# A change to a kernel

A Trainium2 kernel in raw Bass for eight cores. Each change is traced through the code before it is run; then its result is given, and at the end why.

## The inputs

From the reference program:

~~~python
D_MODEL = 2048
BATCH = 4
SEQ = 2048
DEPTH = 1
HEAD_DIM = 64
N_Q_HEADS = 16
N_KV_HEADS = 2
GQA_GROUP = N_Q_HEADS // N_KV_HEADS
ATTN_WIDTH = N_Q_HEADS * HEAD_DIM
KV_WIDTH = N_KV_HEADS * HEAD_DIM
WINDOW = 128
BLOCK = 128
MIX_WIDTH = D_MODEL
CONV_WIDTH = MIX_WIDTH - ATTN_WIDTH
CONV_KERNEL = 31
IN_WIDTH = ATTN_WIDTH + 2 * KV_WIDTH + 2 * CONV_WIDTH
D_FF = 5632
LN_EPS = 1e-5
DEEPNORM_ALPHA = (2.0 * DEPTH) ** 0.25
DEEPNORM_BETA = (8.0 * DEPTH) ** -0.25
ATTN_SCALE = 1.0 / math.sqrt(HEAD_DIM)
def setup_inputs(seed: int = 0) -> dict:
    key = jax.random.key(seed)
    ks = jax.random.split(key, 24)
    L = DEPTH
    nrm = lambda k, shape, s: jax.random.normal(k, shape, jnp.float32) * s
    gain = lambda k, n: 1.0 + nrm(k, (L, n), 0.02)
    return {
        "x": nrm(ks[0], (BATCH, SEQ, D_MODEL), 1.0),
        "ffn1_w_gate": nrm(ks[1], (L, D_MODEL, D_FF), D_MODEL ** -0.5),
        "ffn1_w_up": nrm(ks[2], (L, D_MODEL, D_FF), D_MODEL ** -0.5),
        "ffn1_w_down": nrm(ks[3], (L, D_FF, D_MODEL), D_FF ** -0.5 * DEEPNORM_BETA),
        "ln1_g": gain(ks[4], D_MODEL),
        "ln1_b": nrm(ks[5], (L, D_MODEL), 0.02),
        "w_in": nrm(ks[6], (L, D_MODEL, IN_WIDTH), D_MODEL ** -0.5),
        "b_in": nrm(ks[7], (L, IN_WIDTH), 0.02),
        "attn_sinks": nrm(ks[8], (L, N_Q_HEADS), 0.5),
        "conv_dw_w": nrm(ks[9], (L, CONV_KERNEL, CONV_WIDTH), CONV_KERNEL ** -0.5),
        "conv_dw_b": nrm(ks[10], (L, CONV_WIDTH), 0.02),
        "conv_ln_g": gain(ks[11], CONV_WIDTH),
        "conv_ln_b": nrm(ks[12], (L, CONV_WIDTH), 0.02),
        "w_out": nrm(ks[13], (L, MIX_WIDTH, D_MODEL), MIX_WIDTH ** -0.5 * DEEPNORM_BETA),
        "b_out": nrm(ks[14], (L, D_MODEL), 0.02),
        "ln2_g": gain(ks[15], D_MODEL),
        "ln2_b": nrm(ks[16], (L, D_MODEL), 0.02),
        "ffn2_w_gate": nrm(ks[17], (L, D_MODEL, D_FF), D_MODEL ** -0.5),
        "ffn2_w_up": nrm(ks[18], (L, D_MODEL, D_FF), D_MODEL ** -0.5),
        "ffn2_w_down": nrm(ks[19], (L, D_FF, D_MODEL), D_FF ** -0.5 * DEEPNORM_BETA),
        "ln3_g": gain(ks[20], D_MODEL),
        "ln3_b": nrm(ks[21], (L, D_MODEL), 0.02),
    }
~~~

## The kernel

This version passes the check below. Parts that the changes do not touch are left out, as marked.

~~~python
from contextlib import ExitStack
import numpy as np
import concourse.bass as bass
import concourse.mybir as mybir
from concourse.bass_utils import run_bass_kernel_spmd
F32 = mybir.dt.float32
BF16 = mybir.dt.bfloat16
AF = mybir.ActivationFunctionType
ALU = mybir.AluOpType
AX = mybir.AxisListType
D = 2048
DFF = 5632
NFC = DFF // 128
KC = D // 128
T = 1152
TOWN = 1024
ALPHA = 2.0 ** 0.25
EPS = 1e-5
EPSA = EPS / ALPHA ** 2
NEG = -30000.0
FB = 11
NFB = NFC // FB
NW = 8
G3 = [(0, 384), (384, 384), (768, 384)]
G2 = [(128, 512), (640, 512)]
GQ = [(128, 256), (384, 384), (768, 384)]
GV = [(96, 352), (448, 352), (800, 352)]
TILES = {1: list(range(9)), 2: list(range(1, 9))}
C_LN1G, C_LN1B, C_LN2G, C_LN2B = 0, 16, 32, 48
C_BIN = 64
C_CW = 90
C_CB = 346
C_CLG = 354
C_CLB = 362
C_SINK = 370
C_FLAG = 386
NCOL = 387
D_NSINK, D_HBG, D_EPS, D_EPSA = 0, 16, 24, 25
NCOL2 = 26
V_G1, V_B1, V_BO, V_G2, V_B2, V_G3, V_B3 = range(7)
NB = 32
NTG = 8
HS = 4 * (NTG - 1) + 1024
SA, SB, PO, PT = 4, 5, 6, 7
class Mem:
    def __init__(self, nc, stack):
        self.nc = nc
        self.stack = stack
        self.sems = {}
    def sb(self, name, shape, dt):
        return self.stack.enter_context(self.nc.sbuf_tensor(name, shape, dt))
    def sem(self, name):
        if name not in self.sems:
            self.sems[name] = self.stack.enter_context(self.nc.semaphore(name))
        return self.sems[name]
def rs(i):
    return (i + 8) % 9
def places(order):
    return {key: i for i, key in enumerate(order)}
def ffn_groups(f):
    return G3 if f == 1 else G2
def pair_order(f):
    if f == 1:
        first = [(0, 0), (1, 0), (0, 1), (1, 1), (2, 0), (2, 1), (0, 2), (1, 2), (2, 2)]
        nfirst = 3
    else:
        first = [(0, 0), (1, 0), (0, 1), (1, 1)]
        nfirst = 2
    ng = len(ffn_groups(f))
    out = [(0, c, g) for c, g in first]
    out += [(0, c, g) for c in range(nfirst, FB) for g in range(ng)]
    return out + [(fb, c, g) for fb in range(1, NFB) for c in range(FB) for g in range(ng)]
def down_order(f, fb):
    if fb < NFB - 1:
        return [(dq, i) for dq in range(4) for i in TILES[f]]
    if f == 1:
        return [(dq, i) for dq in range(2) for i in TILES[f]] + [(dq, i) for i in TILES[f] for dq in (2, 3)]
    return [(dq, i) for i in TILES[f] for dq in range(4)]
def kvq_order():
    return [(u, g) for g in range(3) for u in range(6)] + [(u, g) for u in range(6, 10) for g in range(3)]
PAIRS = {f: pair_order(f) for f in (1, 2)}
PAIR_AT = {f: places(PAIRS[f]) for f in (1, 2)}
DOWN = {(f, fb): down_order(f, fb) for f in (1, 2) for fb in range(NFB)}
DOWN_AT = {key: places(DOWN[key]) for key in DOWN}
OUT = [(dq, i) for dq in range(4) for i in TILES[2]]
OUT_BANK = [4, 5, 6, 7, 2, 3, 0, 1] + [j % 4 for j in range(8, 32)]
OUT_FREE = [0] * 8 + [max(q for q in range(j) if OUT_BANK[q] == OUT_BANK[j]) + 1 for j in range(8, 32)]
KVQ = kvq_order()
KVQ_AT = places(KVQ)
def mix_order():
    out = []
    for cc in range(8):
        for gi in range(3):
            out.append(("in", cc, gi))
            if gi == 1 and cc > 0:
                out.append(("conv", cc - 1, 0))
    return out + [("conv", 7, 0)]
MIX = mix_order()
MIX_AT = places(MIX)
PARKED = [5, 6, 7, 8]
AFF1 = PARKED + [1, 2, 3, 4]
LAG = 2
def n_down(f, fb):
    return fb * 4 * len(TILES[f])
def last_bank(pos):
    return 4 + pos if pos < 2 else (pos - 2) % 4
def down_slot(f, it):
    if f == 1 and it == 15:
        return 2, 1
    if f == 2 and it >= 14:
        return it - 12, 1
    return it % 2, it // 2 + 1
N_GU = 2 * NFC
W_KVQ = N_GU
W_CONV = W_KVQ + 10
W_OUT = W_CONV + 16
W_F2 = W_OUT + 16
N_W = W_F2 + N_GU
def w_done(w):
    if w < N_GU or w >= W_F2:
        f, v = (1, w) if w < N_GU else (2, w - W_F2)
        fb, c = divmod(v // 2, FB)
        at = PAIR_AT[f][(fb, c, len(ffn_groups(f)) - 1)]
        return ("pe_gate%d" if v % 2 == 0 else "pe_up%d") % f, at + 1
    if w < W_CONV:
        return "pe_kvq", KVQ_AT[(w - W_KVQ, 2)] + 1
    if w < W_OUT:
        v = w - W_CONV
        return ("pe_ca" if v % 2 == 0 else "pe_cg"), (v // 2 + 1) * 3
    return "pe_out", 8 * ((w - W_OUT) // 4 + 1)
def w_wait(e, m, w):
    e.wait_ge(m.sem("w%d" % (w % NW)), 16 * (w // NW + 1))
def pe_unit(e, m, w, out, src, signal):
    for k in range(KC):
        mm = e.matmul(out, m.wring[:, w % NW, k, :], src(k), start=(k == 0), stop=(k == KC - 1))
    mm.then_inc(signal, 1)
def pe_tiles_normal(e, m, ln, n):
    e.wait_ge(m.sem("act_xb" + ln), 8 * n)
    e.wait_ge(m.sem("dve_xb" + ln), 8 * n)
def pe_turn(e, m, ln, n):
    if ln == "1" and n == 0:
        e.wait_ge(m.sem("idb"), 16)
    e.wait_ge(m.sem("act_tn" + ln), n + 1)
    for b in range(2):
        if n > 0:
            e.wait_ge(m.sem(("act_xb" if b == 0 else "dve_xb") + ln), 8 * n)
        for k in range(8):
            mm = e.transpose(m.psb[b][:, k * 128:(k + 1) * 128],
                             m.tn[:, n % 2, (8 * b + k) * 128:(8 * b + k + 1) * 128], m.idb[:, 0:128])
        mm.then_inc(m.sem("pe_tr" + ln), 1)
def pe_pair(e, m, f, i):
    fb, c, g = PAIRS[f][i]
    t0, n = ffn_groups(f)[g]
    wg = (0 if f == 1 else W_F2) + 2 * (fb * FB + c)
    if i >= 2:
        e.wait_ge(m.sem("dve_h%d" % f), i - 1)
    if g == 0:
        w_wait(e, m, wg)
    if f == 1 and fb == 0 and c == 0:
        for k in range(KC):
            if k % 4 == 0:
                e.wait_ge(m.sem("x%d_%d" % (g, k // 4)), 16)
            mm = e.matmul(m.ps[2 * (i % 2)][:, 0:n], m.wring[:, wg % NW, k, :], m.xb[:, k, t0:t0 + n],
                          start=(k == 0), stop=(k == KC - 1))
        mm.then_inc(m.sem("pe_gate1"), 1)
    else:
        if f == 2 and fb == 0 and c == 0:
            pe_tiles_normal(e, m, "2", 4 * (g + 1))
        pe_unit(e, m, wg, m.ps[2 * (i % 2)][:, 0:n], lambda k: m.xb[:, k, t0:t0 + n], m.sem("pe_gate%d" % f))
    if g == 0:
        w_wait(e, m, wg + 1)
    pe_unit(e, m, wg + 1, m.ps[2 * (i % 2) + 1][:, 0:n], lambda k: m.xb[:, k, t0:t0 + n], m.sem("pe_up%d" % f))
def pe_down(e, m, f, fb, dq, i, bank):
    slot = down_slot(f, fb * 4 + dq)[0]
    for c in range(FB):
        mm = e.matmul(m.ps[bank][:, :], m.hT[:, c, i * 128:(i + 1) * 128], m.dslot[slot][:, c, :],
                      start=(c == 0), stop=(c == FB - 1))
    mm.then_inc(m.sem("pe_dn%d" % f), 1)
def pe_ffn(e, m, f):
    i = 2 if f == 2 else 0
    for fb in range(NFB):
        while i < len(PAIRS[f]) and PAIRS[f][i][0] == fb:
            pe_pair(e, m, f, i)
            i += 1
        base = n_down(f, fb)
        for pos, (dq, tile) in enumerate(DOWN[(f, fb)]):
            d = base + pos
            if dq == 0:
                g = tile // 3 if f == 1 else (tile - 1) // 4
                e.wait_ge(m.sem("dve_h%d" % f), PAIR_AT[f][(fb, FB - 1, g)] + 1)
            if tile == TILES[f][0]:
                slot, times = down_slot(f, fb * 4 + dq)
                e.wait_ge(m.sem("d%d_%d" % (f, slot)), 16 * times)
            if fb < NFB - 1:
                if d >= 2:
                    e.wait_ge(m.sem("dve_r%d" % f), d - 1)
                pe_down(e, m, f, fb, dq, tile, 4 + d % 2)
            else:
                if pos == 2:
                    e.wait_ge(m.sem("dve_h%d" % f), i)
                if pos < 2:
                    e.wait_ge(m.sem("dve_r%d" % f), base)
                elif pos >= 6:
                    e.wait_ge(m.sem("dve_r%d" % f), d - 3)
                pe_down(e, m, f, fb, dq, tile, last_bank(pos))
                if f == 1 and dq == 3 and tile >= LAG:
                    pe_turn(e, m, "1", tile - LAG)
def pe_attn(e, m, it):
    t = it + 3
    if 0 <= t < NB:
        b, i = t // 8, 1 + t % 8
        if t >= 1:
            e.wait_ge(m.sem("dve_s"), 2 * t)
        for a in range(2):
            for half in range(2):
                mm = e.matmul(m.ps[SA if half == 0 else SB][:, a * 256:(a + 1) * 256],
                              m.qT[half * 64:(half + 1) * 64, 2 * b + a, (i - 1) * 128:i * 128],
                              m.kT[half * 64:(half + 1) * 64, (i - 1) * 128:(i + 1) * 128],
                              start=True, stop=True)
                if a == 1:
                    mm.then_inc(m.sem("pe_s"), 1)
    t = it + 1
    if 0 <= t < NB:
        e.wait_ge(m.sem("act_e"), t + 1)
        if t >= 1:
            e.wait_ge(m.sem("act_pT"), t)
        for p in range(4):
            for blk in range(2):
                mm = e.transpose(m.psb[1][:, (p * 2 + blk) * 128:(p * 2 + blk + 1) * 128],
                                 m.e_buf[:, t % 2, p, blk * 128:(blk + 1) * 128], m.idb[:, 0:128])
        mm.then_inc(m.sem("pe_pT"), 1)
    t = it
    if 0 <= t < NB:
        i = 1 + t % 8
        e.wait_ge(m.sem("act_pT"), t + 1)
        if t >= 1:
            e.wait_ge(m.sem("dve_ao"), t)
        if t >= 2:
            e.wait_ge(m.sem("act_ao"), t // 2)
        for p in range(4):
            for blk in range(2):
                mm = e.matmul(m.ps[PO][:, p * 64:(p + 1) * 64], m.pT[:, t % 2, p * 2 + blk, :],
                              m.vv[:, i - 1 + blk, (p // 2) * 64:(p // 2 + 1) * 64],
                              start=(blk == 0), stop=(blk == 1))
        mm.then_inc(m.sem("pe_po"), 1)
def pe_attn_tail(e, m, it):
    t = it - 1
    if 0 <= t < NB and t % 2 == 1:
        e.wait_ge(m.sem("dve_ao"), t + 1)
        for c in range(2):
            for blk in range(2):
                mm = e.transpose(m.psb[0][:, 512 + (c * 2 + blk) * 128:512 + (c * 2 + blk + 1) * 128],
                                 m.ao[:, (t // 2) % 2, blk, c * 128:(c + 1) * 128], m.idb[:, 0:128])
        mm.then_inc(m.sem("pe_ao"), 1)
def pe_mix_free(e, m, n):
    if n < 2:
        return
    kind, cc, gi = MIX[n - 2]
    if kind == "in":
        e.wait_ge(m.sem("dve_glu"), 3 * cc + gi + 1)
    else:
        e.wait_ge(m.sem("act_cv"), 4 * (cc + 1))
def pe_in(e, m, cc, gi, it):
    n = MIX_AT[("in", cc, gi)]
    t0, size = GV[gi]
    wa = W_CONV + 2 * cc
    pe_mix_free(e, m, n)
    if gi == 0:
        w_wait(e, m, wa)
    pe_unit(e, m, wa, m.ps[2 * (n % 2)][:, 0:size], lambda k: m.xb[:, k, t0:t0 + size], m.sem("pe_ca"))
    pe_attn_tail(e, m, it)
    if gi == 0:
        w_wait(e, m, wa + 1)
    pe_unit(e, m, wa + 1, m.ps[2 * (n % 2) + 1][:, 0:size], lambda k: m.xb[:, k, t0:t0 + size], m.sem("pe_cg"))
def pe_conv(e, m, cc, it):
    n = MIX_AT[("conv", cc, 0)]
    pe_mix_free(e, m, n)
    if cc < 7:
        e.wait_ge(m.sem("hs"), 64 * (cc + 1))
    e.wait_ge(m.sem("dve_dg"), cc + 1)
    hs = m.hs if cc < 7 else m.hs7
    for gi in range(2):
        if cc == 7:
            e.wait_ge(m.sem("hs7_%d" % gi), 64)
        for j in range(NTG):
            for q in range(4):
                mm = e.matmul(m.ps[2 * (n % 2) + gi][32 * q:32 * (q + 1), 0:512], m.dg[:, cc % 2, q * NTG + j, :],
                              hs[:, q, 4 * j + gi * 512:4 * j + gi * 512 + 512],
                              start=(j == 0), stop=(j == NTG - 1))
        mm.then_inc(m.sem("pe_cv"), 1)
        if gi == 0:
            pe_attn_tail(e, m, it)
def pe_program(e, m):
    pe_ffn(e, m, 1)
    pe_turn(e, m, "1", 7)
    it = -3
    for j, (u, g) in enumerate(KVQ):
        w = W_KVQ + u
        t0, n = (G3 if u < 2 else GQ)[g]
        if g == 0:
            w_wait(e, m, w)
        if u == 0:
            pe_tiles_normal(e, m, "1", 3 * (g + 1))
        if j >= 4:
            e.wait_ge(m.sem("act_kvq"), j - 3)
        else:
            e.wait_ge(m.sem("dve_r1"), n_down(1, NFB) - 3 + j)
        pe_unit(e, m, w, m.ps[(j + 2) % 4][:, 0:n], lambda k: m.xb[:, k, t0:t0 + n], m.sem("pe_kvq"))
        if j == 1:
            pe_turn(e, m, "1", 8)
        if j == 17:
            e.wait_ge(m.sem("act_kvq"), KVQ_AT[(1, 2)] + 1)
            pe_tiles_normal(e, m, "1", 9)
            for i in range(8):
                mm = e.transpose(m.psb[1][:, i * 128:(i + 1) * 128], m.vT[:, i * 128:(i + 1) * 128], m.idb[:, 0:128])
            mm.then_inc(m.sem("pe_v"), 1)
            e.transpose(m.psb[0][:, 0:128], m.vT[:, 1024:1152], m.idb[:, 0:128]).then_inc(m.sem("pe_v"), 1)
        if j >= 18 and j % 2 == 1:
            if j == 19:
                e.wait_ge(m.sem("act_kvq"), 18)
            if j == 21:
                e.wait_ge(m.sem("dve_v"), 2)
            pe_attn_tail(e, m, it)
            pe_attn(e, m, it)
            it += 1
    e.wait_ge(m.sem("act_kvq"), len(KVQ))
    for n in range(len(MIX) - 1):
        kind, cc, gi = MIX[n]
        if kind == "in":
            pe_in(e, m, cc, gi, it)
        else:
            pe_conv(e, m, cc, it)
        pe_attn(e, m, it)
        it += 1
    def half(j, lo, hi):
        dq, i = OUT[j]
        t0 = (i - 1) * 128
        for k in range(lo, hi):
            src = m.qT[:, k, t0:t0 + 128] if k < 8 else m.hall[:, k - 8, t0:t0 + 128]
            w = m.wout_at(dq, k)
            mm = e.matmul(m.ps[OUT_BANK[j]][:, :], src, w, start=(k == 0), stop=(k == KC - 1))
        return mm
    e.wait_ge(m.sem("act_ao"), NB // 2)
    w_wait(e, m, W_OUT)
# ... lines 345 to 359 left out
    e.wait_ge(m.sem("dve_s2c"), 14)
    e.matmul(m.ps[1][:], m.avgC[:], m.S2c[:, 512:1024], start=True, stop=True).then_inc(m.sem("pe_stc"), 1)
    w_wait(e, m, W_OUT + 2)
    w_wait(e, m, W_OUT + 3)
    e.wait_ge(m.sem("dve_nmrc"), 2)
    half(6, 0, 8)
    half(7, 0, 8)
    for g in range(2):
        for k in range(8, KC):
            e.wait_ge(m.sem("act_co"), g * 8 + k - 7)
            for j in range(4 * g, 4 * g + 4):
                mm = half(j, k, k + 1)
                if k == KC - 1:
                    mm.then_inc(m.sem("pe_out"), 1)
    for j in range(8, len(OUT)):
        dq, i = OUT[j]
        if i == 1:
            for kq in range(4):
                w_wait(e, m, W_OUT + 4 * dq + kq)
        e.wait_ge(m.sem("dve_o"), OUT_FREE[j])
        half(j, 0, KC).then_inc(m.sem("pe_out"), 1)
        if dq == 3 and i - 1 >= LAG:
            pe_turn(e, m, "2", i - 1 - LAG)
    pe_turn(e, m, "2", 6)
    e.wait_ge(m.sem("dve_o"), 30)
    pe_pair(e, m, 2, 0)
    pe_turn(e, m, "2", 7)
    e.wait_ge(m.sem("dve_o"), 32)
    pe_pair(e, m, 2, 1)
    pe_ffn(e, m, 2)
def act_std(e, m, ln, i, value, sign=1.0):
    e.wait_ge(m.sem("dve_st" + ln), value)
    e.activation(m.st[:, i, 2:3], m.st[:, i, 1:2], AF.Sqrt, bias=m.cst2[:, D_EPSA:D_EPSA + 1],
                 scale=sign).then_inc(m.sem("act_std" + ln), 1)
def act_tn(e, m, ln, n):
    i = n if ln == "1" else n + 1
    e.wait_ge(m.sem("dve_st" + ln), 3 * (n + 1))
    if n >= 2:
        e.wait_ge(m.sem("pe_tr" + ln), 2 * (n - 1))
    e.activation(m.tn[:, n % 2, :], m.r[:, rs(i), :], AF.Identity, bias=m.st[:, i, 3:4],
                 scale=m.st[:, i, 2:3]).then_inc(m.sem("act_tn" + ln), 1)
def act_xb(e, m, ln, n):
    i = n if ln == "1" else n + 1
    gc, bc = (C_LN1G, C_LN1B) if ln == "1" else (C_LN2G, C_LN2B)
    e.wait_ge(m.sem("pe_tr" + ln), 2 * n + 1)
    for k in range(8):
        e.activation(m.xb[:, k, i * 128:(i + 1) * 128], m.psb[0][:, k * 128:(k + 1) * 128], AF.Identity,
                     bias=m.cst[:, bc + k:bc + k + 1],
                     scale=m.cst[:, gc + k:gc + k + 1]).then_inc(m.sem("act_xb" + ln), 1)
def act_silu(e, m, f, i):
    fb, c, g = PAIRS[f][i]
    n = ffn_groups(f)[g][1]
    e.wait_ge(m.sem("pe_gate%d" % f), i + 1)
    if i >= 2:
        e.wait_ge(m.sem("dve_h%d" % f), i - 1)
    e.activation(m.sil[:, i % 2, 0:n], m.ps[2 * (i % 2)][:, 0:n], AF.Silu).then_inc(m.sem("act_sil%d" % f), 1)
def act_kvq(e, m, j):
    u, g = KVQ[j]
    t0, n = (G3 if u < 2 else GQ)[g]
    out = m.kT[:, t0:t0 + n] if u == 0 else m.vT[:, t0:t0 + n] if u == 1 else m.qT[:, u - 2, t0 - 128:t0 - 128 + n]
    col = C_BIN + (8 if u == 0 else 9 if u == 1 else u - 2)
    e.wait_ge(m.sem("pe_kvq"), j + 1)
    e.activation(out, m.ps[(j + 2) % 4][:, 0:n], AF.Identity, bias=m.cst[:, col:col + 1],
                 scale=1.0).then_inc(m.sem("act_kvq"), 1)
def act_attn(e, m, it):
    t = it + 2
    if 0 <= t < NB:
        sv = m.stt[:, t % 4, :]
        e.wait_ge(m.sem("dve_sm"), 4 * (t + 1))
        if t >= 2:
            e.wait_ge(m.sem("pe_pT"), t - 1)
        for p in range(4):
            e.activation(m.e_buf[:, t % 2, p, :], m.s_buf[:, t % 2, p, :], AF.Exp, bias=sv[:, 4 + p:5 + p],
                         scale=1.0, accum_out=sv[:, 8 + p:9 + p])
        e.activation(sv[:, 16:20], sv[:, 12:16], AF.Exp).then_inc(m.sem("act_e"), 1)
    t = it + 1
    if 0 <= t < NB:
        e.wait_ge(m.sem("pe_pT"), t + 1)
        if t >= 2:
            e.wait_ge(m.sem("pe_po"), t - 1)
        e.activation(m.pT[:, t % 2].rearrange("p a b -> p (a b)"), m.psb[1][:, :], AF.Copy).then_inc(m.sem("act_pT"), 1)
def act_attn_tail(e, m, it):
    t = it - 1
    if 0 <= t < NB and t % 2 == 1:
        b, i = t // 8, t % 8
        e.wait_ge(m.sem("pe_ao"), t // 2 + 1)
        e.activation(m.qT[:, 2 * b:2 * b + 2, (i - 1) * 128:(i + 1) * 128],
                     m.psb[0][:, 512:1024].rearrange("p (c t) -> p c t", c=2), AF.Copy).then_inc(m.sem("act_ao"), 1)
def act_conv(e, m, cc):
    b = m.cst[:, C_CB + cc:C_CB + cc + 1]
    n = MIX_AT[("conv", cc, 0)]
    for gi in range(2):
        e.wait_ge(m.sem("pe_cv"), 2 * cc + gi + 1)
        src = m.ps[2 * (n % 2) + gi][:, 0:512]
        e.activation(m.acc(cc, gi), src, AF.Identity, bias=b, scale=1.0).then_inc(m.sem("act_cv"), 1)
        q = 2 * (cc - 1) + gi
        if q >= 2:
            e.wait_ge(m.sem("dve_s2c"), q - 1)
        out = m.S2c[:, gi * 512:(gi + 1) * 512] if cc == 0 else m.sqc[q % 2]
        e.activation(out, src, AF.Square, bias=b, scale=1.0).then_inc(m.sem("act_cv"), 1)
def act_conv_rstd(e, m, g):
    e.wait_ge(m.sem("pe_stc"), g + 1)
    e.activation(m.m2c[:, g, :], m.ps[0][:, :], AF.Square).then_inc(m.sem("act_m2c"), 1)
    e.wait_ge(m.sem("dve_varc"), g + 1)
    e.activation(m.m2c[:, g, :], m.m2c[:, g, :], AF.Ln, bias=m.cst2[:, D_EPS:D_EPS + 1], scale=1.0).then_inc(m.sem("act_lnc"), 1)
    e.wait_ge(m.sem("act_lnc"), g + 1)
    e.activation(m.S1c[:, g * 512:(g + 1) * 512], m.m2c[:, g, :], AF.Exp, scale=-0.5).then_inc(m.sem("act_rstdc"), 1)
def act_program(e, m):
    for i in range(len(PAIRS[1])):
        act_silu(e, m, 1, i)
    e.wait_ge(m.sem("cst"), 32)
    e.wait_ge(m.sem("idb"), 16)
    e.wait_ge(m.sem("dve_cst"), 4)
    for n in range(9):
# ... lines 474 to 478 left out
    it = -3
# ... lines 480 to 487 left out
    for n in range(len(MIX) - 1):
        kind, cc, gi = MIX[n]
        act_attn_tail(e, m, it)
        if kind == "in":
# ... lines 492 to 495 left out
            e.activation(m.th[:, q % 2, :], m.ps[2 * (n % 2) + 1][:, 0:352], AF.Tanh,
                         bias=m.cst2[:, D_HBG + cc:D_HBG + cc + 1], scale=0.5).then_inc(m.sem("act_th"), 1)
        act_attn(e, m, it)
        it += 1
        if kind == "conv":
            if cc == 0:
                e.wait_ge(m.sem("park"), 16 * len(PARKED))
            act_conv(e, m, cc)
    act_conv(e, m, 7)
    act_conv_rstd(e, m, 0)
    act_conv_rstd(e, m, 1)
    for g in range(2):
        for k in range(8):
            e.wait_ge(m.sem("dve_addc"), g * 8 + k + 1)
            e.activation(m.hall[:, k, g * 512:(g + 1) * 512], m.acc(k, g), AF.Silu,
                         bias=m.cst[:, C_CLB + k:C_CLB + k + 1],
                         scale=m.cst[:, C_CLG + k:C_CLG + k + 1]).then_inc(m.sem("act_co"), 1)
    for n in range(8):
        act_std(e, m, "2", n + 1, 3 * n + 1)
        if n >= LAG:
            act_xb(e, m, "2", n - LAG)
        act_tn(e, m, "2", n)
    act_xb(e, m, "2", 6)
    for i in range(len(PAIRS[2])):
        act_silu(e, m, 2, i)
        if i == 0:
            act_xb(e, m, "2", 7)
    base = n_down(2, NFB - 1)
    for pos, (dq, i) in enumerate(DOWN[(2, NFB - 1)]):
        if dq == 1 and i > 1:
            act_std(e, m, "3", i - 1, 3 * (i - 1) - 1, -1.0)
        if i == 8:
# ... lines 528 to 531 left out
        x = m.r[:, rs(i), dq * 512:(dq + 1) * 512]
        e.activation(m.sil[:, 0, :], x, AF.Identity, scale=1.0 / D,
                     accum_out=m.bst[:, i, dq, 0:1]).then_inc(m.sem("act_s3"), 1)
        e.activation(m.sil[:, 1, :], x, AF.Square, scale=D ** -0.5,
                     accum_out=m.bst[:, i, dq, 1:2]).then_inc(m.sem("act_s3"), 1)
    act_std(e, m, "3", 8, 22)
def dve_bn(e, m, ln, i, dq, done, value):
    e.wait_ge(m.sem(done), value)
    e.bn_stats(m.bst[:, i, dq, :], m.r[:, rs(i), dq * 512:(dq + 1) * 512]).then_inc(m.sem("dve_bn" + ln), 1)
def dve_stats(e, m, ln, i, n, nbn):
    st = m.sem("dve_st" + ln)
    s = m.st[:, i, :]
    e.wait_ge(m.sem("dve_bn" + ln), nbn)
    e.bn_aggr(s[:, 0:2], m.bst[:, i].rearrange("p a b -> p (a b)")).then_inc(st, 1)
    e.wait_ge(m.sem("act_std" + ln), n + 1)
    e.reciprocal(s[:, 2:3], s[:, 2:3]).then_inc(st, 1)
    e.wait_ge(st, 3 * n + 2)
    e.scalar_tensor_tensor(s[:, 3:4], s[:, 0:1], -1.0, s[:, 2:3], ALU.mult, ALU.mult).then_inc(st, 1)
def dve_xb(e, m, ln, n):
    i = n if ln == "1" else n + 1
    gc, bc = (C_LN1G, C_LN1B) if ln == "1" else (C_LN2G, C_LN2B)
    e.wait_ge(m.sem("pe_tr" + ln), 2 * n + 2)
    for k in range(8, KC):
        e.tensor_scalar(m.xb[:, k, i * 128:(i + 1) * 128], m.psb[1][:, (k - 8) * 128:(k - 7) * 128],
                        m.cst[:, gc + k:gc + k + 1], m.cst[:, bc + k:bc + k + 1], ALU.mult,
                        ALU.add).then_inc(m.sem("dve_xb" + ln), 1)
def dve_affine(e, m, ln, i):
    own = m.sem("dve_aff" + ln)
    n = i if ln == "1" else i - 1
    p = AFF1.index(i) if ln == "1" else i - 1
    x = m.r[:, rs(i), :]
    e.wait_ge(m.sem("act_tn" + ln), n + 1)
    e.scalar_tensor_tensor(x, x, m.st[:, i, 0:1], m.gb[:, 0, :], ALU.subtract, ALU.mult).then_inc(own, 1)
    e.wait_ge(own, 2 * p + 1)
    e.scalar_tensor_tensor(x, x, m.st[:, i, 2:3], m.gb[:, 1, :], ALU.mult, ALU.add).then_inc(own, 1)
def dve_down(e, m, f, fb, pos):
    rsem = m.sem("dve_r%d" % f)
    dq, i = DOWN[(f, fb)][pos]
    d = n_down(f, fb) + pos
    x = m.r[:, rs(i), dq * 512:(dq + 1) * 512]
    bank = 4 + d % 2 if fb < NFB - 1 else last_bank(pos)
    if fb > 0:
        e.wait_ge(rsem, n_down(f, fb - 1) + DOWN_AT[(f, fb - 1)][(dq, i)] + 1)
    elif f == 1:
        e.wait_ge(m.sem("r%d" % i), 16)
    else:
        e.wait_ge(m.sem("dve_aff2"), 2 * i)
    e.wait_ge(m.sem("pe_dn%d" % f), d + 1)
    e.scalar_tensor_tensor(x, m.ps[bank][:, :], 0.5 / ALPHA, x, ALU.mult, ALU.add).then_inc(rsem, 1)
def dve_pair(e, m, f, i):
    fb, c, g = PAIRS[f][i]
    t0, n = ffn_groups(f)[g]
    e.wait_ge(m.sem("act_sil%d" % f), i + 1)
    e.wait_ge(m.sem("pe_up%d" % f), i + 1)
    e.tensor_tensor(m.hT[:, c, t0:t0 + n], m.sil[:, i % 2, 0:n], m.ps[2 * (i % 2) + 1][:, 0:n],
                    ALU.mult).then_inc(m.sem("dve_h%d" % f), 1)
def dve_ffn(e, m, f):
    i = 0
    for fb in range(NFB):
        while i < len(PAIRS[f]) and PAIRS[f][i][0] == fb:
            dve_pair(e, m, f, i)
            if f == 2 and i == 0:
                dve_xb(e, m, "2", 7)
            if f == 2 and 2 <= i < 10:
                if i == 2:
                    e.wait_ge(m.sem("gb"), 80)
                dve_affine(e, m, "2", i - 1)
            i += 1
        if f == 1 and fb == 0:
            e.wait_ge(m.sem("cst"), 32)
            e.tensor_scalar(m.cst2[:, D_NSINK:D_NSINK + 16], m.cst[:, C_SINK:C_SINK + 16], -1.0, None,
                            ALU.mult).then_inc(m.sem("dve_cst"), 1)
            e.tensor_scalar(m.cst2[:, D_HBG:D_HBG + 8], m.cst[:, C_BIN + 18:C_BIN + 26], 0.5, None,
                            ALU.mult).then_inc(m.sem("dve_cst"), 1)
            e.memset(m.cst2[:, D_EPS:D_EPS + 1], EPS).then_inc(m.sem("dve_cst"), 1)
            e.memset(m.cst2[:, D_EPSA:D_EPSA + 1], EPSA).then_inc(m.sem("dve_cst"), 1)
        if fb < NFB - 1:
            for pos in range(len(DOWN[(f, fb)])):
                dve_down(e, m, f, fb, pos)
def dve_last1(e, m):
    base = n_down(1, NFB - 1)
    for pos, (dq, i) in enumerate(DOWN[(1, NFB - 1)]):
        dve_down(e, m, 1, NFB - 1, pos)
        dve_bn(e, m, "1", i, dq, "dve_r1", base + pos + 1)
        if dq == 3:
            dve_stats(e, m, "1", i, i, pos + 1)
            if i >= LAG:
                dve_xb(e, m, "1", i - LAG)
    dve_xb(e, m, "1", 7)
    dve_xb(e, m, "1", 8)
def dve_last2(e, m):
# ... lines 623 to 625 left out
    for n in range(8):
        i = n + 1
        x, t = m.r[:, rs(n), :], m.st[:, n, :]
        for dq in range(4):
# ... lines 630 to 632 left out
            if n > 0 and dq == 0:
                e.wait_ge(m.sem("act_s3"), 8 * n)
                e.tensor_reduce(t[:, 0:2], m.bst[:, n, :, 0:2].rearrange("p d s -> p s d"), AX.X, ALU.add).then_inc(st, 1)
                e.wait_ge(st, 3 * n - 2)
                e.scalar_tensor_tensor(t[:, 1:2], t[:, 0:1], t[:, 0:1], t[:, 1:2], ALU.mult, ALU.subtract).then_inc(st, 1)
            if n > 0 and dq == 1:
                e.wait_ge(m.sem("act_std3"), n)
                e.reciprocal(t[:, 2:3], t[:, 2:3]).then_inc(st, 1)
                e.scalar_tensor_tensor(x, x, t[:, 0:1], m.g3[:, :], ALU.subtract, ALU.mult).then_inc(ysem, 1)
            if n > 0 and dq == 2:
                e.wait_ge(st, 3 * n)
                e.wait_ge(ysem, 2 * n - 1)
                e.scalar_tensor_tensor(x, x, t[:, 2:3], m.b3[:, :], ALU.mult, ALU.add).then_inc(ysem, 1)
    s = m.st[:, 8, :]
    e.wait_ge(m.sem("dve_bn3"), 4)
# ... lines 648 to 651 left out
    for q in range(4):
        x = m.r[:, rs(8), q * 512:(q + 1) * 512]
        e.scalar_tensor_tensor(x, x, s[:, 0:1], m.g3[:, q * 512:(q + 1) * 512], ALU.subtract, ALU.mult).then_inc(ysem, 1)
        e.wait_ge(ysem, 14 + 2 * q + 1)
        e.scalar_tensor_tensor(x, x, s[:, 2:3], m.b3[:, q * 512:(q + 1) * 512], ALU.mult, ALU.add).then_inc(ysem, 1)
def dve_attn(e, m, it):
    t = it + 2
    if 0 <= t < NB:
# ... lines 660 to 667 left out
        e.scalar_tensor_tensor(sv[:, 4:8], sv[:, 0:4], -1.0, m.cst2[:, D_NSINK + 4 * b:D_NSINK + 4 * b + 4],
                               ALU.mult, ALU.min).then_inc(sm, 1)
        e.wait_ge(sm, 4 * t + 2)
        e.tensor_tensor(sv[:, 12:16], m.cst[:, C_SINK + 4 * b:C_SINK + 4 * b + 4], sv[:, 4:8], ALU.add).then_inc(sm, 1)
        e.memset(sv[:, 8:12], 0.0).then_inc(sm, 1)
    t = it + 3
    if 0 <= t < NB:
# ... lines 675 to 677 left out
        for x, bank in enumerate((SA, SB)):
            e.wait_ge(m.sem("pe_s"), 2 * t + x + 1)
            e.scalar_tensor_tensor(m.s_buf[:, t % 2, 2 * x:2 * x + 2, :], m.ps[bank][:, :].rearrange("p (h k) -> p h k", h=2),
                                   0.125, m.msk[:, mcol:mcol + 256].unsqueeze(1).to_broadcast([128, 2, 256]),
                                   ALU.mult, ALU.add).then_inc(m.sem("dve_s"), 1)
    t = it
    if 0 <= t < NB:
# ... lines 685 to 694 left out
        e.tensor_tensor(
            m.ao[:, (t // 2) % 2, t % 2, :].rearrange("p (a two d) -> p two a d", two=2, d=64),
            m.ps[PO][:, 0:256].rearrange("p (two a d) -> p two a d", two=2, a=2),
            sv[:, 16:20].rearrange("p (two a) -> p two a", two=2).unsqueeze(3).to_broadcast([128, 2, 2, 64]),
            ALU.mult).then_inc(m.sem("dve_ao"), 1)
def dve_diag(e, m, cc):
    if cc >= 2:
        e.wait_ge(m.sem("pe_cv"), 2 * (cc - 1))
    e.tensor_tensor(m.dg[:, cc % 2], m.idb[:, 128:160].unsqueeze(1).to_broadcast([128, 32, 32]),
                    m.cst[:, C_CW + cc * 32:C_CW + (cc + 1) * 32].unsqueeze(2).to_broadcast([128, 32, 32]),
                    ALU.mult).then_inc(m.sem("dve_dg"), 1)
def dve_sumc(e, m, cc):
    s1, s2 = m.sem("dve_s1c"), m.sem("dve_s2c")
# ... lines 708 to 721 left out
def dve_rstd(e, m, g):
    e.wait_ge(m.sem("act_m2c"), g + 1)
    e.tensor_tensor(m.m2c[:, g, :], m.ps[1][:, :], m.m2c[:, g, :], ALU.subtract).then_inc(m.sem("dve_varc"), 1)
    e.wait_ge(m.sem("act_rstdc"), g + 1)
    e.scalar_tensor_tensor(m.S2c[:, g * 512:(g + 1) * 512], m.ps[0][:, :], -1.0, m.S1c[:, g * 512:(g + 1) * 512],
                           ALU.mult, ALU.mult).then_inc(m.sem("dve_nmrc"), 1)
def dve_program(e, m):
    dve_ffn(e, m, 1)
    dve_last1(e, m)
    e.wait_ge(m.sem("gb"), 48)
    e.scalar_tensor_tensor(m.gb[:, 1, :], m.bo[:, :], 1.0 / ALPHA, m.gb[:, 1, :], ALU.mult, ALU.add).then_inc(m.sem("dve_bo"), 1)
    e.wait_ge(m.sem("dve_bo"), 1)
    for i in AFF1:
        dve_affine(e, m, "1", i)
    e.wait_ge(m.sem("dve_aff1"), 16)
    e.memset(m.avgC[:], 1.0 / 1024).then_inc(m.sem("dve_avg"), 1)
    e.wait_ge(m.sem("idb"), 16)
    e.memset(m.hall[:, :, 1056:1058], 0.0).then_inc(m.sem("dve_avg"), 1)
    dve_diag(e, m, 0)
    dve_diag(e, m, 1)
    e.wait_ge(m.sem("pe_v"), 1)
    e.tensor_copy(m.vv[:, 0:8, :], m.psb[1][:, :].rearrange("p (a b) -> p a b", a=8)).then_inc(m.sem("dve_v"), 1)
    e.wait_ge(m.sem("pe_v"), 2)
    e.tensor_copy(m.vv[:, 8, :], m.psb[0][:, 0:128]).then_inc(m.sem("dve_v"), 1)
    it = -3
    for j in range(18, len(KVQ), 2):
        dve_attn(e, m, it)
        it += 1
    for n in range(len(MIX) - 1):
# ... lines 751 to 758 left out
        e.wait_ge(m.sem("act_th"), q + 1)
        e.tensor_scalar(th, th, 1.0, 0.5, ALU.add, ALU.mult).then_inc(m.sem("dve_th"), 1)
        e.wait_ge(m.sem("dve_th"), q + 1)
        e.wait_ge(m.sem("pe_ca"), q + 1)
        e.scalar_tensor_tensor(m.hall[:, cc, gi * 352:(gi + 1) * 352], m.ps[2 * (n % 2)][:, 0:352],
                               m.cst[:, C_BIN + 10 + cc:C_BIN + 11 + cc], th, ALU.add, ALU.mult).then_inc(m.sem("dve_glu"), 1)
        if gi == 0:
            e.wait_ge(m.sem("dve_glu"), q + 1)
            e.tensor_scalar(m.hall[:, cc, 0:32], m.hall[:, cc, 0:32], m.cst[:, C_FLAG:C_FLAG + 1], None,
                            ALU.mult).then_inc(m.sem("dve_halo"), 1)
        if gi == 2 and cc > 0:
            dve_sumc(e, m, cc - 1)
# ... lines 771 to 774 left out
    for g in range(2):
        rstd, nmr = m.S1c[:, g * 512:(g + 1) * 512], m.S2c[:, g * 512:(g + 1) * 512]
        for k in range(8):
            if g == 0 and k == 3:
                dve_rstd(e, m, 1)
            x = m.acc(k, g)
            e.tensor_tensor(x, x, rstd, ALU.mult).then_inc(m.sem("dve_uc"), 1)
            e.wait_ge(m.sem("dve_uc"), g * 8 + k + 1)
            e.wait_ge(m.sem("dve_nmrc"), g + 1)
            e.tensor_tensor(x, x, nmr, ALU.add).then_inc(m.sem("dve_addc"), 1)
    for j, (dq, i) in enumerate(OUT):
# ... lines 786 to 790 left out
        e.wait_ge(m.sem("pe_out"), j + 1)
        e.scalar_tensor_tensor(x, m.ps[OUT_BANK[j]][:, :], 1.0 / ALPHA, x, ALU.mult, ALU.add).then_inc(m.sem("dve_o"), 1)
        dve_bn(e, m, "2", i, dq, "dve_o", j + 1)
        if dq == 3:
# ... lines 795 to 800 left out
def pool_unit(e, m, w):
    if w >= N_W:
        return
    if w >= NW:
        name, value = w_done(w - NW)
        e.wait_ge(m.sem(name), value)
    e.dma_start(out=m.wring[:, w % NW].rearrange("p k f -> p (k f)"), in_=m.wst[w]).then_inc(m.sem("w%d" % (w % NW)), 16)
def pool_x(e, m, g):
    t0, n = G3[g]
    for kq in range(4):
        e.dma_start(out=m.xb[:, kq * 4:(kq + 1) * 4, t0:t0 + n],
                    in_=m.xin[g, :, kq * 4 * n:(kq + 1) * 4 * n].rearrange("p (k t) -> p k t", k=4)
                    ).then_inc(m.sem("x%d_%d" % (g, kq)), 16)
# ... lines 814 to 818 left out
        fb, dq = divmod(it - 2, 4)
# ... lines 820 to 828 left out
def pool_ffn(e, m, f):
    w0 = 0 if f == 1 else W_F2
    for fb in range(NFB):
        for c in range(FB):
            w = w0 + 2 * (fb * FB + c) + NW
            pool_unit(e, m, w)
            pool_unit(e, m, w + 1)
            if fb == 0 and c == 3:
                pool_down(e, m, f, 0)
                pool_down(e, m, f, 1)
# ... lines 839 to 844 left out
def pool_program(e, m):
# ... lines 846 to 853 left out
    for w in (6, 7):
        pool_unit(e, m, w)
    e.dma_start(out=m.idb[:], in_=m.idn_d[:, :]).then_inc(m.sem("idb"), 16)
    pool_ffn(e, m, 1)
    for w in range(W_KVQ + NW, W_F2 + NW):
        pool_unit(e, m, w)
    pool_ffn(e, m, 2)
def sp_row(e, m, out, v):
    e.dma_start(out=out, in_=m.vec_d[v:v + 1, :].to_broadcast([128, D])).then_inc(m.sem("gb"), 16)
def sp_shift_in(e, m, cc, g, lo, hi):
    e.wait_ge(m.sem("hall_out"), 16 * (cc + 1 + (1 if g == 1 else 0)))
    to, sem = (m.hs, "hs") if cc < 7 else (m.hs7, "hs7_%d" % g)
    src = m.hall_d[cc].rearrange("(q p) t -> p q t", q=4)
    for s in range(4):
        e.dma_start(out=to[32 * s:32 * (s + 1), :, lo:hi], in_=src[:, :, 2 + s + lo:2 + s + hi]).then_inc(m.sem(sem), 16)
def sp_shift(e, m, cc):
    if cc < 7:
        e.wait_ge(m.sem("dve_glu"), 3 * (cc + 1))
        e.wait_ge(m.sem("dve_halo"), cc + 1)
        e.dma_start(out=m.hall_d[cc], in_=m.hall[:, cc, :]).then_inc(m.sem("hall_out"), 16)
        if cc == 0:
            e.wait_ge(m.sem("park"), 16 * len(PARKED))
        else:
            e.wait_ge(m.sem("pe_cv"), 2 * cc)
        sp_shift_in(e, m, cc, 0, 0, HS)
        return
    e.wait_ge(m.sem("dve_glu"), 23)
    e.wait_ge(m.sem("dve_halo"), 8)
    e.dma_start(out=m.hall_d[7, :, 0:704], in_=m.hall[:, 7, 0:704]).then_inc(m.sem("hall_out"), 16)
    e.wait_ge(m.sem("pe_cg"), 24)
    sp_shift_in(e, m, 7, 0, 0, 540)
    e.wait_ge(m.sem("dve_glu"), 24)
    e.dma_start(out=m.hall_d[7, :, 704:1058], in_=m.hall[:, 7, 704:1058]).then_inc(m.sem("hall_out"), 16)
    sp_shift_in(e, m, 7, 1, 540, HS)
def sp_program(e, m):
    e.wait_ge(m.sem("pe_gate1"), 9)
    for i in TILES[1]:
        e.dma_start(out=m.r[:, rs(i), :], in_=m.xrow[i * 128:(i + 1) * 128, :]).then_inc(m.sem("r%d" % i), 16)
    e.dma_start(out=m.cst[:], in_=m.cst_d[:, :]).then_inc(m.sem("cst"), 16)
    e.dma_start(out=m.msk[:], in_=m.msk_d[:, :]).then_inc(m.sem("cst"), 16)
    e.wait_ge(m.sem("pe_dn1"), n_down(1, NFB))
    sp_row(e, m, m.gb[:, 0, :], V_G1)
    sp_row(e, m, m.gb[:, 1, :], V_B1)
    sp_row(e, m, m.bo[:, :], V_BO)
    for n, i in enumerate(PARKED):
        e.wait_ge(m.sem("dve_aff1"), 2 * (n + 1))
        e.dma_start(out=m.parked[n], in_=m.r[:, rs(i), :]).then_inc(m.sem("park"), 16)
    e.wait_ge(m.sem("act_tn1"), 9)
    e.wait_ge(m.sem("dve_avg"), 2)
    for cc in range(8):
        sp_shift(e, m, cc)
    for n, i in enumerate(PARKED):
        if n == 0:
            e.wait_ge(m.sem("pe_cv"), 14)
        else:
            e.wait_ge(m.sem("act_co"), 8 + 2 * n)
        e.dma_start(out=m.r[:, rs(i), :], in_=m.parked[n]).then_inc(m.sem("r%d" % i), 16)
    e.wait_ge(m.sem("act_co"), 16)
    sp_row(e, m, m.gb[:, 0, :], V_G2)
    sp_row(e, m, m.gb[:, 1, :], V_B2)
    e.wait_ge(m.sem("pe_up2"), len(PAIRS[2]))
    sp_row(e, m, m.g3[:, :], V_G3)
    sp_row(e, m, m.b3[:, :], V_B3)
    for n in range(7):
        e.wait_ge(m.sem("dve_y"), 2 * (n + 1))
        e.dma_start(out=m.y[n * 128:(n + 1) * 128, :], in_=m.r[:, rs(n + 1), :]).then_inc(m.sem("y"), 16)
    for q in range(4):
        e.wait_ge(m.sem("dve_y"), 14 + 2 * (q + 1))
        e.dma_start(out=m.y[896:1024, q * 512:(q + 1) * 512],
                    in_=m.r[:, rs(8), q * 512:(q + 1) * 512]).then_inc(m.sem("y"), 16)
    e.wait_ge(m.sem("y"), 16 * 11)
def build_program():
    nc = bass.Bass("TRN2", target_bir_lowering=False, dynamic_dma_scratch_size=4096)
    dt_in = lambda name, shape: nc.dram_tensor(name, shape, F32, kind="ExternalInput").ap()
    with ExitStack() as stack:
        m = Mem(nc, stack)
        m.xin = dt_in("xin", [3, 128, KC * 384])
        m.xrow = dt_in("xrow", [T, D])
        m.cst_d = dt_in("cst", [128, NCOL])
        m.vec_d = dt_in("vec", [7, D])
        m.msk_d = dt_in("msk", [128, 512])
        m.idn_d = dt_in("idn", [128, 160])
        m.wst = dt_in("wst", [N_W, 128, KC * 128])
        m.wdn = dt_in("wdn", [2 * NFB * 4, 128, FB * 512])
        m.hall_d = nc.dram_tensor("hall_d", [8, 128, 1058], BF16, kind="Internal").ap()
        m.parked = nc.dram_tensor("parked", [4, 128, D], F32, kind="Internal").ap()
        m.y = nc.dram_tensor("y", [TOWN, D], F32, kind="ExternalOutput").ap()
        sb = m.sb
        m.xb = sb("xb", [128, KC, T], BF16)
        m.r = sb("r", [128, 9, D], F32)
        m.wring = sb("wring", [128, NW, KC, 128], BF16)
        m.cst = sb("cst_sb", [128, NCOL], F32)
        m.cst2 = sb("cst2", [128, NCOL2], F32)
        m.msk = sb("msk_sb", [128, 512], F32)
        m.idb = sb("idb", [128, 160], BF16)
        m.bst = sb("bst", [128, 9, 4, 6], F32)
        m.st = sb("st", [128, 9, 4], F32)
        area = sb("area", [128, 19136], F32)
        def carve(at, shape, dt):
            n = int(np.prod(shape))
            words = n if dt == F32 else n // 2
            ap = area[:, at // 4:at // 4 + words]
            if dt != F32:
                ap = ap.bitcast(dt)
            if len(shape) == 2:
                return ap.rearrange("p (a b) -> p a b", a=shape[0])
            if len(shape) == 3:
                return ap.rearrange("p (a b c) -> p a b c", a=shape[0], b=shape[1])
            return ap
        m.hT = carve(0, [FB, T], BF16)
        m.sil = carve(47872, [2, 512], F32)
        m.tn = carve(51968, [2, D], BF16)
        m.gb = carve(60160, [2, D], F32)
        ring = m.wring[:, 2:5].rearrange("p a b c -> p (a b c)")[:, 0:FB * 512].rearrange("p (c d) -> p c d", c=FB)
# ... lines 968 to 992 left out
        def acc(cc, gi):
            at = 2 * HS + cc * 1024 + gi * 512
            return mix[:, at:at + 512] if cc < 7 else free[:, gi * 512:(gi + 1) * 512]
        m.acc = acc
        def wout_at(dq, k):
            unit = m.wring[:, (W_OUT + 4 * dq + k // 4) % NW].rearrange("p a b -> p (a b)")
            return unit[:, (k % 4) * 512:(k % 4 + 1) * 512]
        m.wout_at = wout_at
        m.ps = [stack.enter_context(nc.psum_tensor("ps%d" % i, [128, 512], F32)) for i in range(8)]
        m.psb = [m.ps[6][:, :].bitcast(BF16), m.ps[7][:, :].bitcast(BF16)]
# ... lines 1003 to 1024 left out
def _masks(half):
    qi = np.arange(128)[:, None]
    kj = np.arange(256)[None, :]
    valid = (kj >= qi + 1) & (kj <= qi + 128)
    mb = np.where(valid, 0.0, NEG).astype(np.float32)
    ma = mb.copy()
    if half == 0:
        ma[:, :128] = NEG
    return np.concatenate([ma, mb], axis=1)
def _head_rows():
    return np.concatenate([np.arange(h * 64, h * 64 + 64) for j in range(8) for h in (j, 8 + j)])
def _in_columns():
    return np.concatenate([_head_rows(), np.arange(1024, 1024 + 256 + 2048)])
def _col_units(W):
    K, N = W.shape
    return W.reshape(K // 128, 128, N // 128, 128).transpose(2, 1, 0, 3).reshape(N // 128, 128, K)
def _pairs(a, b):
    return np.stack([a, b], axis=1).reshape(2 * a.shape[0], a.shape[1], a.shape[2])
def _out_units(W):
    return W.reshape(4, 4, 128, 4, 512).transpose(3, 0, 2, 1, 4).reshape(16, 128, 2048)
def _weight_stream(inp):
    f32 = lambda k: np.asarray(inp[k][0], np.float32)
    win = _col_units(f32("w_in")[:, _in_columns()])
    wout = f32("w_out")[np.concatenate([_head_rows(), np.arange(1024, 2048)])]
    return np.ascontiguousarray(np.concatenate([
        _pairs(_col_units(f32("ffn1_w_gate")), _col_units(f32("ffn1_w_up"))),
        win[8:10], win[0:8], _pairs(win[10:18], win[18:26]), _out_units(wout),
        _pairs(_col_units(f32("ffn2_w_gate")), _col_units(f32("ffn2_w_up")))]))
def _down_parts(W):
    return W.reshape(NFB, FB, 128, 4, 512).transpose(0, 3, 2, 1, 4).reshape(NFB * 4, 128, FB * 512)
def make_in_maps(inp):
    x = np.ascontiguousarray(inp["x"], np.float32)
    shared = {
# ... lines 1058 to 1062 left out
        "idn": np.concatenate([np.eye(128, dtype=np.float32), np.tile(np.eye(32, dtype=np.float32), (4, 1))], axis=1),
# ... lines 1064 to 1078 left out
def kernel(**inputs):
    inp = {k: np.asarray(v) for k, v in inputs.items()}
    nc = build_program()
    in_maps = make_in_maps(inp)
    res = run_bass_kernel_spmd(nc, in_maps, core_ids=list(range(8)))
    out = np.empty((4, 2048, D), np.float32)
    for c in range(8):
        b, half = c // 2, c % 2
        out[b, half * 1024:(half + 1) * 1024] = res.results[c]["y"]
    return out
~~~

## The check

Each version is built for the chip and then run in the instruction-level simulator with its race detector on. The run must end, and the outputs must be finite and agree with the reference within bounds. A version can fail by a data race, a semaphore race, a deadlock, NaN or inf, wrong values, a read of memory that it has not written, or a refusal by the build. The simulator fills memory that was never written with NaN and refuses most reads of bytes that still belong to an earlier tile.

## Change 1, to the kernel above

~~~diff
--- before.py
+++ after.py
@@ -100,6 +100,7 @@
 PARKED = [5, 6, 7, 8]
 AFF1 = PARKED + [1, 2, 3, 4]
 LAG = 2
+NXA = 6
 def n_down(f, fb):
     return fb * 4 * len(TILES[f])
 def last_bank(pos):
@@ -135,19 +136,8 @@
         mm = e.matmul(out, m.wring[:, w % NW, k, :], src(k), start=(k == 0), stop=(k == KC - 1))
     mm.then_inc(signal, 1)
 def pe_tiles_normal(e, m, ln, n):
-    e.wait_ge(m.sem("act_xb" + ln), 8 * n)
-    e.wait_ge(m.sem("dve_xb" + ln), 8 * n)
-def pe_turn(e, m, ln, n):
-    if ln == "1" and n == 0:
-        e.wait_ge(m.sem("idb"), 16)
-    e.wait_ge(m.sem("act_tn" + ln), n + 1)
-    for b in range(2):
-        if n > 0:
-            e.wait_ge(m.sem(("act_xb" if b == 0 else "dve_xb") + ln), 8 * n)
-        for k in range(8):
-            mm = e.transpose(m.psb[b][:, k * 128:(k + 1) * 128],
-                             m.tn[:, n % 2, (8 * b + k) * 128:(8 * b + k + 1) * 128], m.idb[:, 0:128])
-        mm.then_inc(m.sem("pe_tr" + ln), 1)
+    e.wait_ge(m.sem("act_xb" + ln), NXA * n)
+    e.wait_ge(m.sem("dve_xb" + ln), (KC - NXA) * n)
 def pe_pair(e, m, f, i):
     fb, c, g = PAIRS[f][i]
     t0, n = ffn_groups(f)[g]
@@ -203,8 +193,6 @@
                 elif pos >= 6:
                     e.wait_ge(m.sem("dve_r%d" % f), d - 3)
                 pe_down(e, m, f, fb, dq, tile, last_bank(pos))
-                if f == 1 and dq == 3 and tile >= LAG:
-                    pe_turn(e, m, "1", tile - LAG)
 def pe_attn(e, m, it):
     t = it + 3
     if 0 <= t < NB:
@@ -292,7 +280,6 @@
             pe_attn_tail(e, m, it)
 def pe_program(e, m):
     pe_ffn(e, m, 1)
-    pe_turn(e, m, "1", 7)
     it = -3
     for j, (u, g) in enumerate(KVQ):
         w = W_KVQ + u
@@ -306,9 +293,8 @@
         else:
             e.wait_ge(m.sem("dve_r1"), n_down(1, NFB) - 3 + j)
         pe_unit(e, m, w, m.ps[(j + 2) % 4][:, 0:n], lambda k: m.xb[:, k, t0:t0 + n], m.sem("pe_kvq"))
-        if j == 1:
-            pe_turn(e, m, "1", 8)
         if j == 17:
+            e.wait_ge(m.sem("idb"), 16)
             e.wait_ge(m.sem("act_kvq"), KVQ_AT[(1, 2)] + 1)
             pe_tiles_normal(e, m, "1", 9)
             for i in range(8):
@@ -378,12 +364,8 @@
                 w_wait(e, m, W_OUT + 4 * dq + kq)
         e.wait_ge(m.sem("dve_o"), OUT_FREE[j])
         half(j, 0, KC).then_inc(m.sem("pe_out"), 1)
-        if dq == 3 and i - 1 >= LAG:
-            pe_turn(e, m, "2", i - 1 - LAG)
-    pe_turn(e, m, "2", 6)
     e.wait_ge(m.sem("dve_o"), 30)
     pe_pair(e, m, 2, 0)
-    pe_turn(e, m, "2", 7)
     e.wait_ge(m.sem("dve_o"), 32)
     pe_pair(e, m, 2, 1)
     pe_ffn(e, m, 2)
@@ -395,16 +377,16 @@
     i = n if ln == "1" else n + 1
     e.wait_ge(m.sem("dve_st" + ln), 3 * (n + 1))
     if n >= 2:
-        e.wait_ge(m.sem("pe_tr" + ln), 2 * (n - 1))
+        e.wait_ge(m.sem("turn" + ln), 16 * (n - 1))
     e.activation(m.tn[:, n % 2, :], m.r[:, rs(i), :], AF.Identity, bias=m.st[:, i, 3:4],
                  scale=m.st[:, i, 2:3]).then_inc(m.sem("act_tn" + ln), 1)
 def act_xb(e, m, ln, n):
     i = n if ln == "1" else n + 1
     gc, bc = (C_LN1G, C_LN1B) if ln == "1" else (C_LN2G, C_LN2B)
-    e.wait_ge(m.sem("pe_tr" + ln), 2 * n + 1)
-    for k in range(8):
-        e.activation(m.xb[:, k, i * 128:(i + 1) * 128], m.psb[0][:, k * 128:(k + 1) * 128], AF.Identity,
-                     bias=m.cst[:, bc + k:bc + k + 1],
+    e.wait_ge(m.sem("turn" + ln), 16 * (n + 1))
+    for k in range(NXA):
+        x = m.xb[:, k, i * 128:(i + 1) * 128]
+        e.activation(x, x, AF.Identity, bias=m.cst[:, bc + k:bc + k + 1],
                      scale=m.cst[:, gc + k:gc + k + 1]).then_inc(m.sem("act_xb" + ln), 1)
 def act_silu(e, m, f, i):
     fb, c, g = PAIRS[f][i]
@@ -550,10 +532,10 @@
 def dve_xb(e, m, ln, n):
     i = n if ln == "1" else n + 1
     gc, bc = (C_LN1G, C_LN1B) if ln == "1" else (C_LN2G, C_LN2B)
-    e.wait_ge(m.sem("pe_tr" + ln), 2 * n + 2)
-    for k in range(8, KC):
-        e.tensor_scalar(m.xb[:, k, i * 128:(i + 1) * 128], m.psb[1][:, (k - 8) * 128:(k - 7) * 128],
-                        m.cst[:, gc + k:gc + k + 1], m.cst[:, bc + k:bc + k + 1], ALU.mult,
+    e.wait_ge(m.sem("turn" + ln), 16 * (n + 1))
+    for k in range(NXA, KC):
+        x = m.xb[:, k, i * 128:(i + 1) * 128]
+        e.tensor_scalar(x, x, m.cst[:, gc + k:gc + k + 1], m.cst[:, bc + k:bc + k + 1], ALU.mult,
                         ALU.add).then_inc(m.sem("dve_xb" + ln), 1)
 def dve_affine(e, m, ln, i):
     own = m.sem("dve_aff" + ln)
@@ -885,12 +867,19 @@
     e.wait_ge(m.sem("dve_glu"), 24)
     e.dma_start(out=m.hall_d[7, :, 704:1058], in_=m.hall[:, 7, 704:1058]).then_inc(m.sem("hall_out"), 16)
     sp_shift_in(e, m, 7, 1, 540, HS)
+def sp_turn(e, m, ln, n):
+    i = n if ln == "1" else n + 1
+    e.wait_ge(m.sem("act_tn" + ln), n + 1)
+    e.dma_start_transpose(out=m.xb[:, :, i * 128:(i + 1) * 128], in_=m.tn[:, n % 2, :]).then_inc(m.sem("turn" + ln), 16)
 def sp_program(e, m):
     e.wait_ge(m.sem("pe_gate1"), 9)
     for i in TILES[1]:
         e.dma_start(out=m.r[:, rs(i), :], in_=m.xrow[i * 128:(i + 1) * 128, :]).then_inc(m.sem("r%d" % i), 16)
     e.dma_start(out=m.cst[:], in_=m.cst_d[:, :]).then_inc(m.sem("cst"), 16)
     e.dma_start(out=m.msk[:], in_=m.msk_d[:, :]).then_inc(m.sem("cst"), 16)
+    e.wait_ge(m.sem("pe_up1"), len(PAIRS[1]))
+    for n in range(9):
+        sp_turn(e, m, "1", n)
     e.wait_ge(m.sem("pe_dn1"), n_down(1, NFB))
     sp_row(e, m, m.gb[:, 0, :], V_G1)
     sp_row(e, m, m.gb[:, 1, :], V_B1)
@@ -911,6 +900,8 @@
     e.wait_ge(m.sem("act_co"), 16)
     sp_row(e, m, m.gb[:, 0, :], V_G2)
     sp_row(e, m, m.gb[:, 1, :], V_B2)
+    for n in range(8):
+        sp_turn(e, m, "2", n)
     e.wait_ge(m.sem("pe_up2"), len(PAIRS[2]))
     sp_row(e, m, m.g3[:, :], V_G3)
     sp_row(e, m, m.b3[:, :], V_B3)
~~~

### Trace

1. Hunks in the diff's order.
 - `NXA = 6`: splits the 16 chunks of `xb` into 6 for ACT and 10 for DVE.
 - `pe_tiles_normal`: counts become `NXA * n` and `(KC - NXA) * n`. `pe_turn` goes, and with it its waits on `idb`, `act_tn`, `act_xb` and `dve_xb`, and the increments of `pe_tr`.
 - `pe_ffn`, `pe_program`: all calls of `pe_turn` go; an `idb` wait is added at `j == 17`.
 - `act_tn`: the wait for a free `tn` slot moves from `pe_tr` to `turn`, value 16*(n-1).
 - `act_xb`, `dve_xb`: they wait for `turn` at 16*(n+1) and work in place on `xb`, not from PSUM banks 6 and 7.
 - `sp_turn`: new SP DMA, `tn[:, n % 2]` to `xb[:, :, tile]`, +16 on `turn1` or `turn2`.
 - `sp_program`: 9 turns after `pe_up1`, and 8 turns after the G2 and B2 rows.

2. Counts. Each `act_xb` call gives 6 increments and each `dve_xb` call gives 10. For `pe_tiles_normal(..., "1", 9)` the waits are 54 and 90, and 9 calls give 54 and 90. For ln 2 with n = 4 they are 24 and 40, with n = 8 they are 48 and 80. These agree.

3. Is the transpose operand legal? Source `m.tn[:, n % 2, :]` is [128, 2048] BF16 in SBUF; the destination is [128, 16, 128] BF16 in SBUF. The Trainium skill's DMA page asks for HWDGE, an SBUF destination, a 2-byte dtype, partitions in multiples of 16 and 32-byte alignment. The queue is SP, the partition count is 128, and a tile starts at i*256 bytes with a chunk pitch of 2304 bytes, both multiples of 32. Element (t, k*128+p) must go to (p, k, t), as the PE transposes did; the 3-D destination fits that reading. The skill does not say how the builder treats this shape, so nothing printed refuses it.

4. Are there two transposing streams? Only SP issues transposes, and the printed Pool DMAs are plain. One stream remains, so the corruption of two streams does not arise.

5. Is `xb` free when turn 1 writes it? SP waits `pe_up1` at `len(PAIRS[1])`, the last unit that reads `xb` in FFN 1; gate units come earlier on PE, and matmuls finish in program order. Turn 2 comes after `act_co` >= 16, which lies behind the convolutions and hence behind all the `pe_cg` units that read `xb`. Closed.

6. PSUM without `pe_turn`. Banks 6 and 7 are no longer used at the end of FFN 1: `last_bank` gives 4, 5, then 0 to 3. Their first later use is `j == 17`, which now has its own `idb` wait. In the out projection, j = 2 and j = 3 use banks 6 and 7; the code for j below 8 is partly left out, but the removed turns came later than those. The waits that went guarded only the removed transposes.

7. Can SP deadlock? In the first LN SP is held in the turns until `act_tn1` = 9. That needs `dve_st1` = 27, which needs `pe_dn1` and the residuals, all of it loaded earlier. Nothing there needs `gb`, which SP loads afterwards; `dve_affine` comes after `dve_xb(8)`. DVE: `dve_xb(0)` at i = 2 waits `turn1` >= 16, and turn 0 needs only `act_tn1` = 1. For ln 2, the parked rows and `gb` are issued before the turns, and `pe_up2` is waited for after them. `act_xb(7)` follows `act_silu` 0, whose pair 0 needs 4 tiles only. No cycle appears. ACT lines 474 to 478 are left out; the ln 2 loop prints the order std, xb(n-LAG), tn.

8. In-place operands. ACT reads and writes the same `x` AP, exactly coinciding, with `cst` columns as scale and bias; DVE likewise. PE reads `xb` only after both counters. Chunks 0-5 and 6-15 do not meet. Legal.

9. Is `tn` reused safely, and does `turn` name one DMA per wait? Run by hand for ln 1.
 - ACT: `act_tn(0)` and `act_tn(1)` have no `turn` wait, since `if n >= 2` guards it. They need `dve_st1` = 3 and 6. `act_tn1` can thus reach 2 with no transpose finished.
 - SP: `sp_turn` 0 waits `act_tn1` >= 1 and issues; `sp_turn` 1 waits `act_tn1` >= 2 and issues. Nothing on SP waits for `turn1`, so both can be in flight.
 - Waits: `act_xb(0)`, `dve_xb(0)` and `act_tn(2)` all want `turn1` >= 16.
 Which increments meet that 16? The DMA page says up to 16 engines post +1 each, independently, that completion is not FIFO per issuing engine, and that with two DMAs in flight on one semaphore a wait for 16*(k+1) can pass before DMA k has landed. So 10 increments of turn 0 and 6 of turn 1 can satisfy it.

10. Does any other line order them? A middle trip: `act_tn(4)` waits `turn1` >= 48, meaning turns 0 to 2. Turn 3 was issued once `act_tn1` = 4, that is after `act_tn(3)`, which waited `turn1` >= 32. So turns 2 and 3 can overlap, and the wait for 48 is open to both. The last trip: turn 8 is issued when `act_tn1` = 9, after a wait for 112, nominally turns 0 to 6; turns 7 and 8 overlap while `dve_xb(7)` wants 128. Only the wait for 144 in `dve_xb(8)` takes the full sum. The same holds for `turn2`.

11. How does the unchanged code treat shared DMA semaphores? `w%d` is per ring slot, `x%d_%d` and `r%d` are per transfer, `cst` is waited for at its full 32, `gb` at 48, 80 and 112 at batch ends, `park` at 64. `hall_out` is waited for before the next one is issued, and `hs` batches are separated by `pe_cv`. None of these waits falls between two overlapping DMAs. `turn` is the first that does.

12. Consequence in data: an early pass would let `act_xb(0)` read `xb` bytes still being written, and `act_tn(2)` overwrite slot 0 of `tn` while it is read. That would follow from the semaphore fault; the counter ambiguity is the root.

13. Weighing. Shapes, counts, PSUM and cycles close. The fault is in the shared `turn` semaphores: `turn1` >= 16 with turns 0 and 1 unordered. It is present in the program's ordering on any schedule, so a detector that checks ordering should report it at the first such pair. The forecast is a semaphore race; a refusal of the 3-D transpose by the builder is a smaller possibility, and a pass would need the detector to take DMAs of one queue as ordered.

Verdict before the run: it fails with a semaphore race (chance of passing: 14 in 100).

### Result

The version failed with a semaphore race.

~~~text
SemaphoreRace: Activation (I-15306) waits for semaphore $113 turn1 >= 16, which can be met by SP (I-57) (incremented it to 16) and also by SP (I-59) (incremented it to 32): on hardware the wait may pass after either.
~~~

## Trying a fix

Step 9 found it: the message's I-57 and I-59 are `sp_turn` 0 and 1, unordered between themselves, and both can meet the Activation wait for `turn1 >= 16`. Step 10 gives the later pairs and `turn2`. A count per `tn` slot leaves each wait one candidate.

~~~diff
--- before.py
+++ after.py
@@ -378,5 +378,5 @@
     e.wait_ge(m.sem("dve_st" + ln), 3 * (n + 1))
     if n >= 2:
-        e.wait_ge(m.sem("turn" + ln), 16 * (n - 1))
+        e.wait_ge(m.sem("turn%s_%d" % (ln, n % 2)), 16 * (n // 2))
     e.activation(m.tn[:, n % 2, :], m.r[:, rs(i), :], AF.Identity, bias=m.st[:, i, 3:4],
                  scale=m.st[:, i, 2:3]).then_inc(m.sem("act_tn" + ln), 1)
@@ -384,5 +384,5 @@
     i = n if ln == "1" else n + 1
     gc, bc = (C_LN1G, C_LN1B) if ln == "1" else (C_LN2G, C_LN2B)
-    e.wait_ge(m.sem("turn" + ln), 16 * (n + 1))
+    e.wait_ge(m.sem("turn%s_%d" % (ln, n % 2)), 16 * (n // 2 + 1))
     for k in range(NXA):
         x = m.xb[:, k, i * 128:(i + 1) * 128]
@@ -533,5 +533,5 @@
     i = n if ln == "1" else n + 1
     gc, bc = (C_LN1G, C_LN1B) if ln == "1" else (C_LN2G, C_LN2B)
-    e.wait_ge(m.sem("turn" + ln), 16 * (n + 1))
+    e.wait_ge(m.sem("turn%s_%d" % (ln, n % 2)), 16 * (n // 2 + 1))
     for k in range(NXA, KC):
         x = m.xb[:, k, i * 128:(i + 1) * 128]
@@ -871,5 +871,5 @@
     i = n if ln == "1" else n + 1
     e.wait_ge(m.sem("act_tn" + ln), n + 1)
-    e.dma_start_transpose(out=m.xb[:, :, i * 128:(i + 1) * 128], in_=m.tn[:, n % 2, :]).then_inc(m.sem("turn" + ln), 16)
+    e.dma_start_transpose(out=m.xb[:, :, i * 128:(i + 1) * 128], in_=m.tn[:, n % 2, :]).then_inc(m.sem("turn%s_%d" % (ln, n % 2)), 16)
 def sp_program(e, m):
     e.wait_ge(m.sem("pe_gate1"), 9)
~~~

Turn n+2 is issued only after `act_tn(n + 2)`, which waits for turn n on the same slot's semaphore, so its increment follows all that the earlier waits count. The slots end at 80 and 64 for LN 1 and 64 each for LN 2, matching the last waits. Two more semaphores are needed. The element order of the 3-D transpose, and left-out lines that might still name `pe_tr`, remain the main risks. Chance of passing: 77 in 100.

The patched version passed the check.

The run confirms the per-slot counts and clears both doubts of the forecast: the values agree, so the element order is right, and a left-out wait on `pe_tr`, which was a guess, would have deadlocked. The patch cures the fault on both layer norms and gives up nothing, since two turns can still overlap. The patched version was not run on a chip.

## Why change 1 failed

The rule is in the Trainium skill's DMA page: the engines of a DMA finish independently, so two DMAs in flight that share a semaphore can pass a wait early; it advises one semaphore per in-flight slot. Before the change `pe_tr` was raised by matmul-array work of one engine, which completes in program order. On a chip `act_xb(0)` could work on chunks not yet landed, and `act_tn(2)` could overwrite `tn` slot 0 while it is still read (not run).

The trace in hindsight. Steps 9 and 10 decided it.

One false statement is in step 10: "Only the wait for 144 in `dve_xb(8)` takes the full sum." `act_xb` for n = 8 also waits for 16*(8+1) = 144. Step 6's last sentence is also too wide: the removed `idb` wait had covered the later transposes too, the first of them at `j == 17`, which is why the diff adds an `idb` wait there. Step 11's "per transfer" is inexact for `r5` to `r8`: the reload of the parked rows raises each of them a second time. That does no harm, because the first load was waited for in `dve_down` long before.

The patched version passed with the same `dma_start_transpose` operands, which settles step 3's doubt for the builder. Step 7 rested partly on ACT lines left out, and step 6 on the out-projection's left-out start; the pass shows no deadlock or data race there.

To carry over. When PE work signalled in program order is replaced by DMAs, check for each wait on their semaphore whether a second DMA adding to it can already be in flight; a wait for the full sum of all DMAs that can be in flight is safe, and a wait for part of a running total is safe if every increment that it does not count is ordered after the wait or after the increments that it counts.
